# A change to a kernel

A Trainium2 kernel in Tile. Each change is traced through the code before it is run; then its result is given, and at the end why.

## The inputs

From the reference program:

~~~python
D_MODEL = 1024
BATCH = 1
SEQ = 2048
DEPTH = 1
N_MEM = 256
CONV_WIDTH = D_MODEL // 2
CONV_KERNEL = 31
RET_WIDTH = D_MODEL - CONV_WIDTH
RET_HEADS = 4
RET_HEAD_DIM = RET_WIDTH // RET_HEADS
RET_CHUNK = 128
ROPE_BASE = 10000.0
IN_COLS = 2 * CONV_WIDTH + 4 * RET_WIDTH
SPLITS = (CONV_WIDTH, 2 * CONV_WIDTH, 2 * CONV_WIDTH + RET_WIDTH,
          2 * CONV_WIDTH + 2 * RET_WIDTH, 2 * CONV_WIDTH + 3 * RET_WIDTH)
XATTN_HEADS = 4
XATTN_HEAD_DIM = D_MODEL // XATTN_HEADS
D_FF = 4 * D_MODEL
LN_EPS = 1e-5
DN_ALPHA = (2.0 * DEPTH) ** 0.25
DN_BETA = (8.0 * DEPTH) ** -0.25
kernel_name = "deepnorm_conformer_retention_hybrid"
_first_inputs = setup_inputs
_narrow_inputs = setup_inputs
~~~

The reference program's inputs, by name, type and shape:

~~~text
x: float32 [1, 2048, 1024]
mem: float32 [1, 256, 1024]
w_in: float32 [1, 1024, 3072]
conv_w: float32 [1, 31, 512]
conv_b: float32 [1, 512]
conv_ln_g: float32 [1, 512]
conv_ln_b: float32 [1, 512]
ret_gn_g: float32 [1, 512]
ret_gn_b: float32 [1, 512]
w_out: float32 [1, 1024, 1024]
ln1_g: float32 [1, 1024]
ln1_b: float32 [1, 1024]
w_xq: float32 [1, 1024, 1024]
w_xk: float32 [1, 1024, 1024]
w_xv: float32 [1, 1024, 1024]
w_xo: float32 [1, 1024, 1024]
ln2_g: float32 [1, 1024]
ln2_b: float32 [1, 1024]
w_up: float32 [1, 1024, 4096]
w_down: float32 [1, 4096, 1024]
ln3_g: float32 [1, 1024]
ln3_b: float32 [1, 1024]
~~~

## The kernel

This version passes the check below. Parts that the changes do not touch are left out, as marked.

~~~python
import math
from contextlib import ExitStack
import numpy as np
import concourse.bass as bass
import concourse.tile as tile
from concourse import mybir
from concourse.masks import make_identity
from concourse._compat import with_exitstack
F32 = mybir.dt.float32
F32R = mybir.dt.float32r
AF = mybir.ActivationFunctionType
ALU = mybir.AluOpType
PSUM = bass.MemoryType.PSUM
P = 128
D = 1024
S = 2048
KT = D // P
T = 1024
NH = S // T
CW = 512
TAPS = 31
HEADS = 4
HD = 128
NMEM = 256
XH = 4
DFF = 4096
FT = DFF // P
EPS = 1e-5
ALPHA = 2.0 ** 0.25
BUFS = {"X": 16, "Ya": 10, "Yb": 6, "Z": 8, "R": 4, "B": 2, "Ha": 2, "Hb": 3, "Hc": 3}
@with_exitstack
def hybrid_layer(ctx: ExitStack, tc: tile.TileContext, a: dict, out: bass.AP):
    nc = tc.nc
    pe, dve, act, pool, sp = nc.tensor, nc.vector, nc.scalar, nc.gpsimd, nc.sync
    scratch = ctx.enter_context(tc.tile_pool(name="scratch", bufs=1, space=bass.MemoryType.DRAM))
    cu_d = scratch.tile([4, P, S], F32, name="cu_d")
    rt_d = scratch.tile([4, P, S], F32, name="rt_d")
    x1_d = scratch.tile([S, D], F32, name="x1_d")
    x2_d = scratch.tile([S, D], F32, name="x2_d")
    const = ctx.enter_context(tc.tile_pool(name="const", bufs=1))
    small = ctx.enter_context(tc.tile_pool(name="small", bufs=4))
    slots = ctx.enter_context(tc.tile_pool(name="slots", bufs=1))
    psum = ctx.enter_context(tc.tile_pool(name="psum", bufs=1, space=PSUM))
    def sb(tag, shape, name, dtype=F32):
        return slots.tile(shape, dtype, name=name, tag=tag, bufs=BUFS[tag])
    def pp(name, cols=512):
        return psum.tile([P, cols], F32, name=name, tag="p", bufs=3)
    def pt_(name):
        return psum.tile([P, 512], F32, name=name, tag="t", bufs=1)
    def psm(name, cols=512):
        return psum.tile([P, cols], F32, name=name, tag="s", bufs=2)
    def pw(name):
        return psum.tile([P, 1024], F32, name=name, tag="w", bufs=1)
    last_load = [None]
    def follow(ins, other):
        tc.add_manual_dep(ins.ins, other.ins.name,
                          mybir.DependencyInfo(mybir.DependencyClass.NoSync, mybir.DependencyReason.DATA),
                          reason="load order")
    def load(dst, src):
        i = sp.dma_start(dst, src)
        if last_load[0] is not None:
            follow(i, last_load[0])
        last_load[0] = i
        return i
    ident = const.tile([P, P], F32, name="ident")
    make_identity(nc, ident)
    eps_t = const.tile([P, 1], F32, name="eps_t")
    pool.memset(eps_t, EPS)
    mhalf = const.tile([P, 4], F32, name="mhalf")
    pool.memset(mhalf, -0.5)
    def passes(ps, lhi, llo, rhi, rlo, first, last):
        pe.matmul(ps, lhsT=lhi, rhs=rhi, start=first, stop=False)
        pe.matmul(ps, lhsT=lhi, rhs=rlo, start=False, stop=False)
        return pe.matmul(ps, lhsT=llo, rhs=rhi, start=False, stop=last)
    def lo_pool(lo, raw, hi):
        pool.tensor_tensor(lo, raw, hi.bitcast(F32), op=ALU.subtract)
    def lo_dve(lo, raw, hi):
        dve.tensor_tensor(lo, raw, hi.bitcast(F32), op=ALU.subtract)
    def mean_rstd(src, width):
        n = width // 512
        st = small.tile([P, 2, 6], F32, name="st", tag="st")
        for i in range(n):
            dve.bn_stats(st[:, i, :], src[:, i * 512:(i + 1) * 512])
        mv = small.tile([P, 2], F32, name="mv", tag="mv")
        dve.bn_aggr(mv, st[:, :n, :])
        rs = small.tile([P, 1], F32, name="rs", tag="rs")
        pool.tensor_tensor(rs, mv[:, 1:2], eps_t, op=ALU.add)
        pool.tensor_tensor(rs, rs, mhalf[:, :1], op=ALU.pow)
        return mv, rs
    def layer_norm(z, g, b, dst, fast=False):
        mv, rs = mean_rstd(z, D)
        if fast:
            for n in range(2):
                sl = slice(n * 512, (n + 1) * 512)
                dve.scalar_tensor_tensor(z[:, sl], z[:, sl], mv[:, 0:1], g[:, sl], op0=ALU.subtract, op1=ALU.mult)
                dve.scalar_tensor_tensor(z[:, sl], z[:, sl], rs, b[:, sl], op0=ALU.mult, op1=ALU.add)
                sp.dma_start(dst[:, sl], z[:, sl])
            return None
        nb = small.tile([P, 1], F32, name="nb", tag="nb")
        dve.scalar_tensor_tensor(nb, mv[:, 0:1], -1.0, rs, op0=ALU.mult, op1=ALU.mult)
        act.activation(z, z, AF.Identity, scale=rs, bias=nb)
        pool.tensor_tensor(z, z, g, op=ALU.mult)
        dve.tensor_tensor(z, z, b, op=ALU.add)
        return sp.dma_start(dst, z)
    convw = const.tile([P, 4, TAPS], F32, name="convw")
    convb = const.tile([P, 4], F32, name="convb")
    halo = const.tile([P, 4, TAPS - 1], F32, name="halo")
    mask = const.tile([P, P], F32, name="mask")
    vsc = const.tile([P, HEADS], F32, name="vsc")
    epsn = const.tile([P, HEADS], F32, name="epsn")
    gng = const.tile([P, HEADS], F32, name="gng")
    gnb = const.tile([P, HEADS], F32, name="gnb")
    def load_consts():
        load(convw, a["conv_w"])
        load(convb, a["conv_b"])
        load(mask, a["mask"])
        load(vsc, a["vsc"])
        load(epsn, a["epsn"])
        load(gng, a["ret_gn_g"])
        load(gnb, a["ret_gn_b"])
        dve.tensor_scalar(convw, convw, 0.5, None, op0=ALU.mult)
        dve.tensor_scalar(gng, gng, 0.5, None, op0=ALU.mult)
        dve.tensor_scalar(gnb, gnb, 0.5, None, op0=ALU.mult)
    pending = []
    def pump(n):
        for _ in range(min(n, len(pending))):
            pending.pop(0)()
    def queue_conv(h, c, u):
        state = {}
        def first():
            state["acc"] = pw("cacc")
            dve.tensor_scalar(state["acc"], u[:, 0:T], convw[:, c, 0:1], convb[:, c:c + 1],
                              op0=ALU.mult, op1=ALU.add)
        def tap(k):
            dve.scalar_tensor_tensor(state["acc"], u[:, k:k + T], convw[:, c, k:k + 1],
                                     state["acc"], op0=ALU.mult, op1=ALU.add)
        def last():
            tap(TAPS - 1)
            ev = sb("Z", [P, T], "cev")
            act.copy(ev, state["acc"])
            sp.dma_start(cu_d[c, :, h * T:(h + 1) * T], ev)
        pending.append(first)
        for k in range(1, TAPS - 1):
            pending.append(lambda k=k: tap(k))
        pending.append(last)
    def load_x(h, tb, k):
        raw = sb("R", [P, 2, 512], "xraw")
        t0 = h * T + tb * 512
        load(raw, a["xT"][:, k:k + 2, t0:t0 + 512])
        hi = sb("X", [P, 2, 512], "xhi", F32R)
        lo = sb("X", [P, 2, 512], "xlo", F32R)
        act.copy(hi, raw)
        lo_dve(lo, raw, hi)
        return hi, lo
    def load_w(g, k):
        raw = sb("R", [P, 2, 384], "wraw")
        load(raw, a["w_in"][g][:, k:k + 2, :])
        hi = sb("Ya" if k < 6 else "Yb", [P, 2, 384], "whi", F32R)
        lo = sb("Ya" if k < 4 else "Yb", [P, 2, 384], "wlo", F32R)
        act.copy(hi, raw)
        lo_pool(lo, raw, hi)
        return hi, lo
    cd = [(1.0 - 2.0 ** (-5 - i)) ** P for i in range(HEADS)]
    states = sb("Z", [P, 2, HEADS, P], "states")
    later = []
    def tick(mms, flush=False):
        while later:
            cur = later[:]
            later.clear()
            for fn in cur:
                nxt = fn(mms)
                if nxt is not None:
                    later.append(nxt)
            mms = None
            if not flush:
                break
    def behind(ins, mms, at):
        if mms:
            follow(ins, mms[min(at, len(mms) - 1)])
    def head_tile(h, hd, tt, xs, wg, sg, gn):
        xt = xs[tt // 4]
        tk = slice((tt % 4) * P, (tt % 4 + 1) * P)
        gi = h * (T // P) + tt
        aux = sb("Hc", [P, 4, P], "aux")
        sp.dma_start(aux[:, 0:2, :], a["rope"][gi])
        ps = pp("pjh", 384)
        mms = []
        for k in range(KT):
            xh, xl = xt[k // 2]
            wh, wl = wg[k // 2]
            mms.append(passes(ps, xh[:, k % 2, tk], xl[:, k % 2, tk], wh[:, k % 2, :], wl[:, k % 2, :], k == 0, k == KT - 1))
        qk4 = ps[:, 0:256].rearrange("p (g s d) -> p g s d", g=2, s=2)
        rab = sb("Ha", [P, 512], "rab")
        def v4(t):
            return t.rearrange("p (g s d) -> p g s d", g=2, s=2)
        def tab(i):
            return aux[:, i, :].rearrange("p (s d) -> p s d", s=2).unsqueeze(1).broadcast_to([P, 2, 2, 64])
        dve.tensor_tensor(v4(rab[:, 0:256]), qk4, tab(0), op=ALU.mult)
        dve.tensor_tensor(v4(rab[:, 256:512]), qk4[:, :, ::-1, :], tab(1), op=ALU.mult)
        vt = aux[:, 2, :]
        act.activation(vt, ps[:, 256:384], AF.Copy, scale=vsc[:, hd:hd + 1])
        qkb = sb("Hb", [P, 512], "qkb")
        qk, qkT = qkb[:, 0:256], qkb[:, 256:512]
        pool.tensor_tensor(qk, rab[:, 0:256], rab[:, 256:512], op=ALU.add)
        new, old = states[:, gi % 2, hd, :], states[:, (gi + 1) % 2, hd, :]
        sT = aux[:, 3, :]
        j = tt % 4
        if j == 0:
            gn["yr"] = sb("B", [P, 2, 512], "yr")
            gn["bst"] = small.tile([P, 4, 6], F32, name="bst", tag="bst")
            gn["mv"] = small.tile([P, 4, 2], F32, name="mv4", tag="mv4")
        yr, bst, mv4 = gn["yr"], gn["bst"], gn["mv"]
        ysb = yr[:, 0, :]
        def s1(mms):
            pt = pt_("pt")
            behind(pe.transpose(pt[:, 0:P], qk[:, 0:P], ident), mms, 4)
            pe.transpose(pt[:, P:2 * P], qk[:, P:2 * P], ident)
            act.copy(qkT, pt[:, 0:256])
            psW = psm("psW", P)
            behind(pe.matmul(psW, lhsT=qk[:, P:2 * P], rhs=vt, start=True, stop=True), mms, 5)
            if gi == 0:
                act.copy(new, psW)
            else:
                dve.scalar_tensor_tensor(new, old, cd[hd], psW, op0=ALU.mult, op1=ALU.add)
            psS = psm("psS", P)
            behind(pe.matmul(psS, lhsT=qkT[:, P:2 * P], rhs=qkT[:, 0:P], start=True, stop=True), mms, 7)
            dve.scalar_tensor_tensor(sT, psS, 1.0 / cd[hd], mask, op0=ALU.mult, op1=ALU.mult)
            return s2
        def s2(mms):
            psY = psm("psY", P)
            behind(pe.matmul(psY, lhsT=sT, rhs=vt, start=True, stop=gi == 0), mms, 2)
            if gi:
                pe.matmul(psY, lhsT=qkT[:, 0:P], rhs=old, start=False, stop=True)
            act.copy(ysb[:, j * P:(j + 1) * P], psY)
            dve.bn_stats(bst[:, j, :], ysb[:, j * P:(j + 1) * P])
            dve.bn_aggr(mv4[:, j, :], bst[:, j, :])
            if j < 3:
                return None
            rs4 = small.tile([P, 4], F32, name="rs4", tag="rs4")
            pool.tensor_tensor(rs4, mv4[:, :, 1], epsn[:, hd:hd + 1].broadcast_to([P, 4]), op=ALU.add)
            pool.tensor_tensor(rs4, rs4, mhalf, op=ALU.pow)
            for i in range(4):
                y = ysb[:, i * P:(i + 1) * P]
                dve.tensor_scalar(y, y, mv4[:, i, 0:1], rs4[:, i:i + 1], op0=ALU.subtract, op1=ALU.mult)
            return s3
        def s3(mms):
            pyt = pt_("pyt")
            for i in range(4):
                t = pe.transpose(pyt[:, i * P:(i + 1) * P], ysb[:, i * P:(i + 1) * P], ident)
                if i == 0:
                    behind(t, mms, 1)
            r = yr[:, 1, :]
            act.activation(r, pyt, AF.Identity, scale=gng[:, hd:hd + 1], bias=gnb[:, hd:hd + 1])
            tb = tt // 4
            pool.tensor_tensor(r, r, sg[:, tb * 512:(tb + 1) * 512], op=ALU.mult)
            t0 = h * T + tb * 512
            sp.dma_start(rt_d[hd, :, t0:t0 + 512], r)
        tick(mms)
        later.append(s1)
    KP = range(0, KT, 2)
    groups = [(h, c, part) for h in range(NH) for c in range(4) for part in range(2)]
    wq = {}
    def load_group(i):
        if i < len(groups):
            h, c, part = groups[i]
            wq[i] = [load_w(c + 4 * part, k) for k in KP]
    xs = [[], []]
    wq[0] = []
    for k in KP:
        xs[0].append(load_x(0, 0, k))
        wq[0].append(load_w(0, k))
    load_consts()
    xs[1] = [load_x(0, 1, k) for k in KP]
    load_group(1)
    nxs = None
    for gi, (h, c, part) in enumerate(groups):
        wg = wq.pop(gi)
        if part == 0:
            u = sb("Z", [P, TAPS - 1 + T], "u")
            if h == 0:
                pool.memset(u[:, :TAPS - 1], 0.0)
            else:
                pool.tensor_copy(u[:, :TAPS - 1], halo[:, c, :])
            sg = sb("Z", [P, T], "sg")
            for tb in range(2):
                ps = [pp("pj") for _ in range(3)]
                th = sb("Z", [P, 2, 512], "th")
                o = TAPS - 1 + tb * 512
                mms = []
                def proj(j, k):
                    wh, wl = wg[k // 2]
                    xh, xl = xs[tb][k // 2]
                    w = slice(j * P, (j + 1) * P)
                    mms.append(passes(ps[j], wh[:, k % 2, w], wl[:, k % 2, w], xh[:, k % 2, :], xl[:, k % 2, :],
                                      k == 0, k == KT - 1))
                if gi == 0 and tb == 0:
                    for k in range(KT):
                        for j in (1, 0, 2):
                            proj(j, k)
                else:
                    for j in (1, 0, 2):
                        for k in range(KT):
                            proj(j, k)
                act.activation(th[:, 0, :], ps[1], AF.Tanh, scale=0.5)
                dve.scalar_tensor_tensor(u[:, o:o + 512], th[:, 0, :], 1.0, ps[0], op0=ALU.add, op1=ALU.mult)
                act.activation(th[:, 1, :], ps[2], AF.Tanh, scale=0.5)
                dve.scalar_tensor_tensor(sg[:, tb * 512:(tb + 1) * 512], th[:, 1, :], 1.0, ps[2],
                                         op0=ALU.add, op1=ALU.mult)
                tick(mms)
                if tb == 0:
                    load_group(gi + 2)
                pump(8)
            if h + 1 < NH:
                pool.tensor_copy(halo[:, c, :], u[:, T:T + TAPS - 1])
            pump(TAPS)
            queue_conv(h, c, u)
        else:
            gn = {}
            for tt in range(T // P):
                head_tile(h, c, tt, xs, wg, sg, gn)
                if tt == 3 and c == 3 and h + 1 < NH:
                    nxs = [[load_x(h + 1, tb, k) for k in KP] for tb in range(2)]
                if tt == 3:
                    load_group(gi + 2)
                pump(2)
            if nxs is not None:
                xs, nxs = nxs, None
    wout = {}
    def load_out(k):
        raw = sb("R", [P, D], "worw")
        load(raw, a["w_out"][k])
        hi = sb("X", [P, D], "wohi", F32R)
        lo = sb("X", [P, D], "wolo", F32R)
        act.copy(hi, raw)
        (lo_pool if k % 2 else lo_dve)(lo, raw, hi)
        wout[k] = (hi, lo)
    def bcast(tag, names, width):
        t = sb(tag, [P, len(names), width], "bc_" + names[0])
        for i, n in enumerate(names):
            load(t[:, i, :], a[n].partition_broadcast(P))
        return [t[:, i, :] for i in range(len(names))]
    order = [4, 5, 6, 7, 0, 1, 2, 3]
    for k in order:
        load_out(k)
    clg, clb = bcast("Ya", ["conv_ln_g", "conv_ln_b"], CW)
    blk = {}
    ready = {}
    def prep_b(tt, mms=None):
        if tt % 2 == 0:
            t0 = tt * P
            for nm, src in (("c", cu_d), ("r", rt_d)):
                blk[nm] = sb("Ya", [P, 4, 256], nm + "blk")
                load(blk[nm], src[:, :, t0:t0 + 256].rearrange("c p t -> p c t"))
        cblk, rblk = blk["c"], blk["r"]
        tk = slice((tt % 2) * P, (tt % 2 + 1) * P)
        xr = sb("Z", [P, D], "xr")
        load(xr, a["x"][tt * P:(tt + 1) * P, :])
        hhi = sb("Yb", [P, KT, P], "hhi", F32R)
        hlo = sb("Yb", [P, KT, P], "hlo", F32R)
        act.copy(hhi[:, 4:8, :], rblk[:, :, tk])
        lo_pool(hlo[:, 4:8, :], rblk[:, :, tk], hhi[:, 4:8, :])
        pt = pt_("bt")
        for c in range(4):
            t = pe.transpose(pt[:, c * P:(c + 1) * P], cblk[:, c, tk], ident)
            if c == 0:
                behind(t, mms, 2)
        mv, rs = mean_rstd(pt, CW)
        z = sb("Ha", [P, CW], "z")
        dve.scalar_tensor_tensor(z, pt, mv[:, 0:1], clg, op0=ALU.subtract, op1=ALU.mult)
        dve.scalar_tensor_tensor(z, z, rs, clb, op0=ALU.mult, op1=ALU.add)
        th = sb("Hb", [P, CW], "thb")
        act.activation(th, z, AF.Tanh, scale=0.5)
        dve.scalar_tensor_tensor(z, th, 1.0, z, op0=ALU.add, op1=ALU.mult)
        ready[tt] = (xr, hhi, hlo, z)
    def prep_b2(tt, mms):
        xr, hhi, hlo, z = ready[tt]
        pb = psm("bt2")
        for c in range(4):
            t = pe.transpose(pb[:, c * P:(c + 1) * P], z[:, c * P:(c + 1) * P], ident)
            if c == 0:
                behind(t, mms, 5)
        h2 = hhi[:, 0:4, :].rearrange("p c t -> p (c t)")
        l2 = hlo[:, 0:4, :].rearrange("p c t -> p (c t)")
        act.mul(h2, pb, 0.5)
        dve.scalar_tensor_tensor(l2, pb, 0.5, h2.bitcast(F32), op0=ALU.mult, op1=ALU.subtract)
    def out_b(tt):
        xr, hhi, hlo, _ = ready.pop(tt)
        z1 = sb("Z", [P, D], "z1")
        for n in range(2):
            ps = pp("po")
            sl = slice(n * 512, (n + 1) * 512)
            mms = []
            for i, k in enumerate(order):
                whi, wlo = wout[k]
                mms.append(passes(ps, hhi[:, k, :], hlo[:, k, :], whi[:, sl], wlo[:, sl], i == 0, i == KT - 1))
            if n == 0 and tt + 2 < NT:
                prep_b(tt + 2, mms)
            if n == 0 and tt + 1 < NT and tt >= 1:
                prep_b2(tt + 1, mms)
            dve.scalar_tensor_tensor(z1[:, sl], xr[:, sl], ALPHA, ps, op0=ALU.mult, op1=ALU.add)
        layer_norm(z1, l1g, l1b, x1_d[tt * P:(tt + 1) * P, :])
    NT = S // P
    prep_b(0)
    tick(None, flush=True)
    prep_b2(0, None)
    prep_b(1)
    prep_b2(1, None)
    l1g, l1b = [bcast("B", [n], D)[0] for n in ("ln1_g", "ln1_b")]
    mem = []
    def load_mem():
        for k in range(0, KT, 4):
            raw = sb("R", [P, 4, NMEM], "mraw")
            load(raw, a["memT"][:, k:k + 4, :])
            hi = sb("Ya", [P, 4, NMEM], "mhi", F32R)
            lo = sb("Ya", [P, 4, NMEM], "mlo", F32R)
            act.copy(hi, raw)
            lo_pool(lo, raw, hi)
            mem.append((hi, lo))
    def load_c(w, i, dve_lo):
        raw = sb("R", [P, D], "craw")
        load(raw, a[w][i])
        hi = sb("Yb", [P, D], "chi", F32R)
        lo = sb("Yb", [P, D], "clo", F32R)
        act.copy(hi, raw)
        (lo_dve if dve_lo else lo_pool)(lo, raw, hi)
        return hi, lo
    cw = []
    for tt in range(NT):
        out_b(tt)
        pump(6)
        if tt == 6:
            pump(len(pending))
        if tt == NT - 4:
            load_mem()
            cw.append(load_c("w_xk", 0, False))
    kvT = {}
    for nm, w in (("k", "w_xk"), ("v", "w_xv")):
        tl = []
        for ct in range(KT):
# ... lines 440 to 444 left out
                tl.append((sb("Z", [P, 4, NMEM], "thi", F32R), sb("Z", [P, 4, NMEM], "tlo", F32R)))
# ... lines 446 to 455 left out
    for hd in range(XH):
# ... lines 457 to 473 left out
    def vo_tile(name):
        i = 2 * len(vo) + (name == "vol")
        return sb("Ya" if i < 10 else "Yb", [P, D], name, F32R)
    vh = [[("Ha", "Ha"), ("Hb", "Hc")], [("Hb", "Hb"), ("Hc", "Hc")]]
    for hd in range(XH):
# ... lines 479 to 488 left out
        for n in range(2):
# ... lines 490 to 498 left out
            for mt in range(2):
# ... lines 500 to 505 left out
                act.copy(outs[mt][0][:, sl], ps)
                lo_dve(outs[mt][1][:, sl], ps, outs[mt][0][:, sl])
    stage = {}
    probs = {}
    def d_in(tt, mms):
        xr = sb("Z", [P, D], "xd")
        load(xr, x1_d[tt * P:(tt + 1) * P, :])
        hi = sb("R", [P, KT, P], "dhi", F32R)
        lo = sb("R", [P, KT, P], "dlo", F32R)
        for g in range(2):
            pt = (pt_ if g else psm)("dt")
            for c in range(4):
                o = (g * 4 + c) * P
                t = pe.transpose(pt[:, c * P:(c + 1) * P], xr[:, o:o + P], ident)
                if c == 0:
                    behind(t, mms, 4 * g)
            hs = hi[:, g * 4:(g + 1) * 4, :].rearrange("p c t -> p (c t)")
            act.copy(hs, pt)
            lo_dve(lo[:, g * 4:(g + 1) * 4, :].rearrange("p c t -> p (c t)"), pt, hs)
        stage[tt] = (xr, hi, lo)
    def d_score(tt, n, ps):
        xr, hi, lo = stage[tt]
        mms = []
        sl = slice(n * 512, (n + 1) * 512)
        for k in range(KT):
            qh, ql = qk_t[k // 2, n]
            mms.append(passes(ps[:, sl], hi[:, k, :], lo[:, k, :], qh[:, k % 2, :], ql[:, k % 2, :],
                              k == 0, k == KT - 1))
        return mms
    def d_soft(tt, n, ps, pr, mx, sm):
        sl = slice(n * 512, (n + 1) * 512)
        h2 = slice(2 * n, 2 * n + 2)
        dve.tensor_reduce(mx[:, h2], ps[:, sl].rearrange("p (h m) -> p h m", h=2), op=ALU.max,
                          axis=mybir.AxisListType.X)
        dve.tensor_scalar(mx[:, h2], mx[:, h2], -1.0 / 16.0, None, op0=ALU.mult)
        for i in range(2):
            hd = 2 * n + i
            ms = slice(hd * NMEM, (hd + 1) * NMEM)
            act.activation(pr[:, ms], ps[:, ms], AF.Exp, scale=1.0 / 16.0,
                           bias=mx[:, hd:hd + 1], accum_out=sm[:, hd:hd + 1])
        dve.reciprocal(sm[:, h2], sm[:, h2])
        for i in range(2):
            hd = 2 * n + i
            ms = slice(hd * NMEM, (hd + 1) * NMEM)
            dve.tensor_scalar(pr[:, ms], pr[:, ms], sm[:, hd:hd + 1], None, op0=ALU.mult)
    ph = [[("Ha", "Ha"), ("Hb", "Hb")], [("Hb", "Hc"), ("Hc", "Hc")]]
    def d_probs(tt, mms):
        pr = probs[tt]
        parts = []
        for g in range(2):
            pt = (psm if g else pt_)("dp")
            for c in range(4):
                o = (g * 4 + c) * P
                t = pe.transpose(pt[:, c * P:(c + 1) * P], pr[:, o:o + P], ident)
                if c == 0:
                    behind(t, mms, 4 * g)
            ta, tb_ = ph[tt % 2][g]
            hi = sb(ta, [P, 512], "phi", F32R)
            lo = sb(tb_, [P, 512], "plo", F32R)
            act.copy(hi, pt)
            lo_dve(lo, pt, hi)
            parts.append((hi, lo))
        probs[tt] = parts
    def d_out(tt):
        xr = stage.pop(tt)[0]
        parts = probs.pop(tt)
        z2 = sb("Z", [P, D], "z2")
        for n in range(2):
            ps = pp("po")
            sl = slice(n * 512, (n + 1) * 512)
            for k in range(KT):
                hi, lo = parts[k // 4]
                c = slice((k % 4) * P, (k % 4 + 1) * P)
                passes(ps, hi[:, c], lo[:, c], vo[k][0][:, sl], vo[k][1][:, sl], k == 0, k == KT - 1)
            dve.scalar_tensor_tensor(z2[:, sl], xr[:, sl], ALPHA, ps, op0=ALU.mult, op1=ALU.add)
        return layer_norm(z2, l2g, l2b, x2_d[tt * P:(tt + 1) * P, :])
    d_in(0, None)
    d_in(1, None)
    l2g, l2b = [bcast("B", [n], D)[0] for n in ("ln2_g", "ln2_b")]
    stores = {}
    for tt in range(NT + 1):
        if tt < NT:
            pr = sb("Z", [P, D], "pr")
            sm = small.tile([P, XH], F32, name="sm", tag="sm")
            mx = small.tile([P, XH], F32, name="mx", tag="mx")
            ps = pw("psc")
            mm0 = d_score(tt, 0, ps)
            d_soft(tt, 0, ps, pr, mx, sm)
            if tt >= 1:
                d_probs(tt - 1, mm0)
            mm1 = d_score(tt, 1, ps)
            d_soft(tt, 1, ps, pr, mx, sm)
            probs[tt] = pr
            if tt + 2 < NT:
                d_in(tt + 2, mm1)
        else:
            d_probs(tt - 1, None)
        if tt >= 1:
            stores[tt - 1] = d_out(tt - 1)
    blocks = [[0, 1]] + [list(range(f, f + 3)) for f in range(2, FT, 3)]
    xT = {}
    first_load = [True]
    def eload(dst, src):
        i = load(dst, src)
        if first_load[0]:
            follow(i, stores[NT - 3])
            first_load[0] = False
    def prep(h, tb):
        tl = [(sb("X", [P, 2, 512], "ehi", F32R), sb("X", [P, 2, 512], "elo", F32R)) for _ in KP]
        for i in range(0, 4, 2):
# ... lines 616 to 621 left out
            for kp in range(KT // 2):
                pt = (psm if kp % 2 else pt_)("et")
                p3 = pt.rearrange("p (c t) -> p c t", c=2)
                for c in range(2):
                    for j in range(2):
                        o = (2 * kp + c) * P
                        pe.transpose(p3[:, c, j * P:(j + 1) * P], xr[j][:, o:o + P], ident)
                hs = tl[kp][0][:, :, i * P:(i + 2) * P]
                act.copy(hs, p3)
                lo_dve(tl[kp][1][:, :, i * P:(i + 2) * P], p3, hs)
        xT[h, tb] = tl
    hT = {}
    upw = {}
    def load_up(h, f, tag="Ya"):
        raw = sb("R", [P, D], "uraw")
        eload(raw, a["w_up"][f])
        hi = sb(tag, [P, KT, P], "uhi", F32R)
        lo = sb(tag, [P, KT, P], "ulo", F32R)
        h2, l2 = hi.rearrange("p k m -> p (k m)"), lo.rearrange("p k m -> p (k m)")
        act.copy(h2, raw)
        lo_pool(l2, raw, h2)
        upw[h, f] = (hi, lo)
    def up(h, f, slot):
        hi, lo = upw.pop((h, f))
# ... lines 646 to 652 left out
        for tb in range(2):
# ... lines 654 to 666 left out
    def load_down(h, f):
        raw = sb("R", [P, D], "nraw")
        eload(raw, a["w_down"][f])
        hi = sb("Ya", [P, D], "nhi", F32R)
        lo = sb("Ya", [P, D], "nlo", F32R)
        act.copy(hi, raw)
        lo_pool(lo, raw, hi)
        wdn[h, f] = (hi, lo)
    acc = {}
    def load_acc(h):
        for tt in range(8):
            t0 = h * T + tt * P
            acc[h, tt] = sb("Z", [P, D], "acc")
            i = sp.dma_start(acc[h, tt], x2_d[t0:t0 + P, :])
            follow(i, stores[NT - 1])
    def down(h, fs, first, last):
        for tt in range(8):
            z = acc[h, tt]
# ... lines 685 to 700 left out
    NB = len(blocks)
    seq = [(h, f, i) for h in range(NH) for fs in blocks for i, f in enumerate(fs)]
# ... lines 703 to 749 left out
_ORDER = ["x", "xT", "memT", "w_in", "conv_w", "conv_b", "conv_ln_g", "conv_ln_b", "ret_gn_g", "ret_gn_b",
          "w_out", "ln1_g", "ln1_b", "w_xq", "w_xk", "w_xv", "w_xo", "ln2_g", "ln2_b", "w_up", "w_down",
          "ln3_g", "ln3_b", "rope", "mask", "vsc", "epsn"]
def kernel(**inputs):
# ... lines 754 to 756 left out
    def tiles(w, cols):
        return w.reshape(KT, P, -1, cols).transpose(2, 1, 0, 3)
    w_in = v["w_in"][0].reshape(KT, P, 6, 4, P)
    groups = [w_in[:, :, [0, 1, 5], c] for c in range(4)] + [w_in[:, :, [2, 3, 4], c] for c in range(4)]
# ... lines 761 to 782 left out
    for n in _ORDER:
        arr = np.ascontiguousarray(lay[n])
        arrays[f"in_{n}_dram"] = arr
        aps[n] = nc.dram_tensor(f"in_{n}_dram", arr.shape, mybir.dt.from_np(arr.dtype), kind="ExternalInput").ap()
    out = nc.dram_tensor("out_0_dram", (S, D), F32, kind="ExternalOutput").ap()
# ... lines 788 to 792 left out
~~~

## The check

Each version is built for the chip and then run in the instruction-level simulator with its race detector on. The run must end, and the outputs must be finite and agree with the reference within bounds. A version can fail by a data race, a semaphore race, a deadlock, NaN or inf, wrong values, a read of memory that it has not written, or a refusal by the build. The simulator fills memory that was never written with NaN and refuses most reads of bytes that still belong to an earlier tile. Tile gives a tile its slot at its first write; tiles of one tag take their slots in the order in which the code first writes them, while other ready work may be reordered; a deadlock over slots is found when the kernel is built.

## Change 1, to the kernel above

~~~diff
--- before.py
+++ after.py
@@ -68,10 +68,29 @@
     pool.memset(eps_t, EPS)
     mhalf = const.tile([P, 4], F32, name="mhalf")
     pool.memset(mhalf, -0.5)
+    pe_last = [None]
+    pinned = [False]
+    def pin(ins):
+        if pinned[0]:
+            if pe_last[0] is not None:
+                follow(ins, pe_last[0])
+            pe_last[0] = ins
+    def matmul(ps, lhsT, rhs, start, stop):
+        pin(pe.matmul(ps, lhsT=lhsT, rhs=rhs, start=start, stop=stop))
+    def transpose(dst, src):
+        pin(pe.transpose(dst, src, ident))
     def passes(ps, lhi, llo, rhi, rlo, first, last):
-        pe.matmul(ps, lhsT=lhi, rhs=rhi, start=first, stop=False)
-        pe.matmul(ps, lhsT=lhi, rhs=rlo, start=False, stop=False)
-        return pe.matmul(ps, lhsT=llo, rhs=rhi, start=False, stop=last)
+        matmul(ps, lhi, rhi, first, False)
+        matmul(ps, lhi, rlo, False, False)
+        matmul(ps, llo, rhi, False, last)
+    def run(units, hooks):
+        hooks = sorted(hooks, key=lambda q: q[0])
+        for i, unit in enumerate(units):
+            while hooks and hooks[0][0] <= i:
+                hooks.pop(0)[1]()
+            unit()
+        for _, fn in hooks:
+            fn()
     def lo_pool(lo, raw, hi):
         pool.tensor_tensor(lo, raw, hi.bitcast(F32), op=ALU.subtract)
     def lo_dve(lo, raw, hi):
@@ -163,32 +182,22 @@
     cd = [(1.0 - 2.0 ** (-5 - i)) ** P for i in range(HEADS)]
     states = sb("Z", [P, 2, HEADS, P], "states")
     later = []
-    def tick(mms, flush=False):
-        while later:
-            cur = later[:]
-            later.clear()
-            for fn in cur:
-                nxt = fn(mms)
-                if nxt is not None:
-                    later.append(nxt)
-            mms = None
-            if not flush:
-                break
-    def behind(ins, mms, at):
-        if mms:
-            follow(ins, mms[min(at, len(mms) - 1)])
-    def head_tile(h, hd, tt, xs, wg, sg, gn):
+    def stages():
+        cur = later[:]
+        later.clear()
+        return cur
+    def head_tile(h, hd, tt, xs, wg, sg, gn, extra):
         xt = xs[tt // 4]
         tk = slice((tt % 4) * P, (tt % 4 + 1) * P)
         gi = h * (T // P) + tt
         aux = sb("Hc", [P, 4, P], "aux")
         sp.dma_start(aux[:, 0:2, :], a["rope"][gi])
         ps = pp("pjh", 384)
-        mms = []
-        for k in range(KT):
+        def unit(k):
             xh, xl = xt[k // 2]
             wh, wl = wg[k // 2]
-            mms.append(passes(ps, xh[:, k % 2, tk], xl[:, k % 2, tk], wh[:, k % 2, :], wl[:, k % 2, :], k == 0, k == KT - 1))
+            passes(ps, xh[:, k % 2, tk], xl[:, k % 2, tk], wh[:, k % 2, :], wl[:, k % 2, :], k == 0, k == KT - 1)
+        run([lambda k=k: unit(k) for k in range(KT)], stages() + extra)
         qk4 = ps[:, 0:256].rearrange("p (g s d) -> p g s d", g=2, s=2)
         rab = sb("Ha", [P, 512], "rab")
         def v4(t):
@@ -211,120 +220,52 @@
             gn["mv"] = small.tile([P, 4, 2], F32, name="mv4", tag="mv4")
         yr, bst, mv4 = gn["yr"], gn["bst"], gn["mv"]
         ysb = yr[:, 0, :]
-        def s1(mms):
+        def s1():
             pt = pt_("pt")
-            behind(pe.transpose(pt[:, 0:P], qk[:, 0:P], ident), mms, 4)
-            pe.transpose(pt[:, P:2 * P], qk[:, P:2 * P], ident)
+            transpose(pt[:, 0:P], qk[:, 0:P])
+            transpose(pt[:, P:2 * P], qk[:, P:2 * P])
             act.copy(qkT, pt[:, 0:256])
             psW = psm("psW", P)
-            behind(pe.matmul(psW, lhsT=qk[:, P:2 * P], rhs=vt, start=True, stop=True), mms, 5)
+            matmul(psW, qk[:, P:2 * P], vt, True, True)
             if gi == 0:
                 act.copy(new, psW)
             else:
                 dve.scalar_tensor_tensor(new, old, cd[hd], psW, op0=ALU.mult, op1=ALU.add)
+        def s2():
             psS = psm("psS", P)
-            behind(pe.matmul(psS, lhsT=qkT[:, P:2 * P], rhs=qkT[:, 0:P], start=True, stop=True), mms, 7)
+            matmul(psS, qkT[:, P:2 * P], qkT[:, 0:P], True, True)
             dve.scalar_tensor_tensor(sT, psS, 1.0 / cd[hd], mask, op0=ALU.mult, op1=ALU.mult)
-            return s2
-        def s2(mms):
+            later.append((2, s3))
+        def s3():
             psY = psm("psY", P)
-            behind(pe.matmul(psY, lhsT=sT, rhs=vt, start=True, stop=gi == 0), mms, 2)
+            matmul(psY, sT, vt, True, gi == 0)
             if gi:
-                pe.matmul(psY, lhsT=qkT[:, 0:P], rhs=old, start=False, stop=True)
+                matmul(psY, qkT[:, 0:P], old, False, True)
             act.copy(ysb[:, j * P:(j + 1) * P], psY)
             dve.bn_stats(bst[:, j, :], ysb[:, j * P:(j + 1) * P])
             dve.bn_aggr(mv4[:, j, :], bst[:, j, :])
             if j < 3:
-                return None
+                return
             rs4 = small.tile([P, 4], F32, name="rs4", tag="rs4")
             pool.tensor_tensor(rs4, mv4[:, :, 1], epsn[:, hd:hd + 1].broadcast_to([P, 4]), op=ALU.add)
             pool.tensor_tensor(rs4, rs4, mhalf, op=ALU.pow)
             for i in range(4):
                 y = ysb[:, i * P:(i + 1) * P]
                 dve.tensor_scalar(y, y, mv4[:, i, 0:1], rs4[:, i:i + 1], op0=ALU.subtract, op1=ALU.mult)
-            return s3
-        def s3(mms):
+            later.append((6, s4))
+        def s4():
             pyt = pt_("pyt")
             for i in range(4):
-                t = pe.transpose(pyt[:, i * P:(i + 1) * P], ysb[:, i * P:(i + 1) * P], ident)
-                if i == 0:
-                    behind(t, mms, 1)
+                transpose(pyt[:, i * P:(i + 1) * P], ysb[:, i * P:(i + 1) * P])
             r = yr[:, 1, :]
             act.activation(r, pyt, AF.Identity, scale=gng[:, hd:hd + 1], bias=gnb[:, hd:hd + 1])
             tb = tt // 4
             pool.tensor_tensor(r, r, sg[:, tb * 512:(tb + 1) * 512], op=ALU.mult)
             t0 = h * T + tb * 512
             sp.dma_start(rt_d[hd, :, t0:t0 + 512], r)
-        tick(mms)
-        later.append(s1)
-    KP = range(0, KT, 2)
-    groups = [(h, c, part) for h in range(NH) for c in range(4) for part in range(2)]
-    wq = {}
-    def load_group(i):
-        if i < len(groups):
-            h, c, part = groups[i]
-            wq[i] = [load_w(c + 4 * part, k) for k in KP]
-    xs = [[], []]
-    wq[0] = []
-    for k in KP:
-        xs[0].append(load_x(0, 0, k))
-        wq[0].append(load_w(0, k))
-    load_consts()
-    xs[1] = [load_x(0, 1, k) for k in KP]
-    load_group(1)
-    nxs = None
-    for gi, (h, c, part) in enumerate(groups):
-        wg = wq.pop(gi)
-        if part == 0:
-            u = sb("Z", [P, TAPS - 1 + T], "u")
-            if h == 0:
-                pool.memset(u[:, :TAPS - 1], 0.0)
-            else:
-                pool.tensor_copy(u[:, :TAPS - 1], halo[:, c, :])
-            sg = sb("Z", [P, T], "sg")
-            for tb in range(2):
-                ps = [pp("pj") for _ in range(3)]
-                th = sb("Z", [P, 2, 512], "th")
-                o = TAPS - 1 + tb * 512
-                mms = []
-                def proj(j, k):
-                    wh, wl = wg[k // 2]
-                    xh, xl = xs[tb][k // 2]
-                    w = slice(j * P, (j + 1) * P)
-                    mms.append(passes(ps[j], wh[:, k % 2, w], wl[:, k % 2, w], xh[:, k % 2, :], xl[:, k % 2, :],
-                                      k == 0, k == KT - 1))
-                if gi == 0 and tb == 0:
-                    for k in range(KT):
-                        for j in (1, 0, 2):
-                            proj(j, k)
-                else:
-                    for j in (1, 0, 2):
-                        for k in range(KT):
-                            proj(j, k)
-                act.activation(th[:, 0, :], ps[1], AF.Tanh, scale=0.5)
-                dve.scalar_tensor_tensor(u[:, o:o + 512], th[:, 0, :], 1.0, ps[0], op0=ALU.add, op1=ALU.mult)
-                act.activation(th[:, 1, :], ps[2], AF.Tanh, scale=0.5)
-                dve.scalar_tensor_tensor(sg[:, tb * 512:(tb + 1) * 512], th[:, 1, :], 1.0, ps[2],
-                                         op0=ALU.add, op1=ALU.mult)
-                tick(mms)
-                if tb == 0:
-                    load_group(gi + 2)
-                pump(8)
-            if h + 1 < NH:
-                pool.tensor_copy(halo[:, c, :], u[:, T:T + TAPS - 1])
-            pump(TAPS)
-            queue_conv(h, c, u)
-        else:
-            gn = {}
-            for tt in range(T // P):
-                head_tile(h, c, tt, xs, wg, sg, gn)
-                if tt == 3 and c == 3 and h + 1 < NH:
-                    nxs = [[load_x(h + 1, tb, k) for k in KP] for tb in range(2)]
-                if tt == 3:
-                    load_group(gi + 2)
-                pump(2)
-            if nxs is not None:
-                xs, nxs = nxs, None
+        later.append((4, s1))
+        later.append((8, s2))
+    NT = S // P
     wout = {}
     def load_out(k):
         raw = sb("R", [P, D], "worw")
@@ -340,30 +281,27 @@
             load(t[:, i, :], a[n].partition_broadcast(P))
         return [t[:, i, :] for i in range(len(names))]
     order = [4, 5, 6, 7, 0, 1, 2, 3]
-    for k in order:
-        load_out(k)
-    clg, clb = bcast("Ya", ["conv_ln_g", "conv_ln_b"], CW)
     blk = {}
     ready = {}
-    def prep_b(tt, mms=None):
+    clgb = []
+    def load_b(tt):
         if tt % 2 == 0:
             t0 = tt * P
             for nm, src in (("c", cu_d), ("r", rt_d)):
-                blk[nm] = sb("Ya", [P, 4, 256], nm + "blk")
-                load(blk[nm], src[:, :, t0:t0 + 256].rearrange("c p t -> p c t"))
-        cblk, rblk = blk["c"], blk["r"]
-        tk = slice((tt % 2) * P, (tt % 2 + 1) * P)
+                blk[nm, tt] = blk[nm, tt + 1] = sb("Ya", [P, 4, 256], nm + "blk")
+                load(blk[nm, tt], src[:, :, t0:t0 + 256].rearrange("c p t -> p c t"))
         xr = sb("Z", [P, D], "xr")
         load(xr, a["x"][tt * P:(tt + 1) * P, :])
+        ready[tt] = [xr]
+    def prep_b(tt):
+        cblk, rblk = blk.pop(("c", tt)), blk.pop(("r", tt))
+        clg, clb = clgb
+        tk = slice((tt % 2) * P, (tt % 2 + 1) * P)
+        pt = pt_("bt")
+        for c in range(4):
+            transpose(pt[:, c * P:(c + 1) * P], cblk[:, c, tk])
         hhi = sb("Yb", [P, KT, P], "hhi", F32R)
         hlo = sb("Yb", [P, KT, P], "hlo", F32R)
-        act.copy(hhi[:, 4:8, :], rblk[:, :, tk])
-        lo_pool(hlo[:, 4:8, :], rblk[:, :, tk], hhi[:, 4:8, :])
-        pt = pt_("bt")
-        for c in range(4):
-            t = pe.transpose(pt[:, c * P:(c + 1) * P], cblk[:, c, tk], ident)
-            if c == 0:
-                behind(t, mms, 2)
         mv, rs = mean_rstd(pt, CW)
         z = sb("Ha", [P, CW], "z")
         dve.scalar_tensor_tensor(z, pt, mv[:, 0:1], clg, op0=ALU.subtract, op1=ALU.mult)
@@ -371,41 +309,45 @@
         th = sb("Hb", [P, CW], "thb")
         act.activation(th, z, AF.Tanh, scale=0.5)
         dve.scalar_tensor_tensor(z, th, 1.0, z, op0=ALU.add, op1=ALU.mult)
-        ready[tt] = (xr, hhi, hlo, z)
-    def prep_b2(tt, mms):
+        act.copy(hhi[:, 4:8, :], rblk[:, :, tk])
+        lo_pool(hlo[:, 4:8, :], rblk[:, :, tk], hhi[:, 4:8, :])
+        ready[tt] += [hhi, hlo, z]
+    def prep_b2(tt):
         xr, hhi, hlo, z = ready[tt]
         pb = psm("bt2")
         for c in range(4):
-            t = pe.transpose(pb[:, c * P:(c + 1) * P], z[:, c * P:(c + 1) * P], ident)
-            if c == 0:
-                behind(t, mms, 5)
+            transpose(pb[:, c * P:(c + 1) * P], z[:, c * P:(c + 1) * P])
         h2 = hhi[:, 0:4, :].rearrange("p c t -> p (c t)")
         l2 = hlo[:, 0:4, :].rearrange("p c t -> p (c t)")
         act.mul(h2, pb, 0.5)
         dve.scalar_tensor_tensor(l2, pb, 0.5, h2.bitcast(F32), op0=ALU.mult, op1=ALU.subtract)
-    def out_b(tt):
+    def out_b(tt, hooks):
         xr, hhi, hlo, _ = ready.pop(tt)
         z1 = sb("Z", [P, D], "z1")
-        for n in range(2):
-            ps = pp("po")
+        ps = [pp("po") for _ in range(2)]
+        def unit(n, i):
             sl = slice(n * 512, (n + 1) * 512)
-            mms = []
-            for i, k in enumerate(order):
-                whi, wlo = wout[k]
-                mms.append(passes(ps, hhi[:, k, :], hlo[:, k, :], whi[:, sl], wlo[:, sl], i == 0, i == KT - 1))
-            if n == 0 and tt + 2 < NT:
-                prep_b(tt + 2, mms)
-            if n == 0 and tt + 1 < NT and tt >= 1:
-                prep_b2(tt + 1, mms)
-            dve.scalar_tensor_tensor(z1[:, sl], xr[:, sl], ALPHA, ps, op0=ALU.mult, op1=ALU.add)
+            k = order[i]
+            whi, wlo = wout[k]
+            passes(ps[n], hhi[:, k, :], hlo[:, k, :], whi[:, sl], wlo[:, sl], i == 0, i == KT - 1)
+            if i == KT - 1:
+                dve.scalar_tensor_tensor(z1[:, sl], xr[:, sl], ALPHA, ps[n], op0=ALU.mult, op1=ALU.add)
+        if tt == 0:
+            seq = [(n, i) for q in range(2) for n in range(2) for i in range(4 * q, 4 * q + 4)]
+        else:
+            seq = [(n, i) for n in range(2) for i in range(KT)]
+        run([lambda q=q: unit(*q) for q in seq], hooks)
         layer_norm(z1, l1g, l1b, x1_d[tt * P:(tt + 1) * P, :])
-    NT = S // P
-    prep_b(0)
-    tick(None, flush=True)
-    prep_b2(0, None)
-    prep_b(1)
-    prep_b2(1, None)
-    l1g, l1b = [bcast("B", [n], D)[0] for n in ("ln1_g", "ln1_b")]
+    def start_b():
+        for k in order[:4]:
+            load_out(k)
+        clgb.extend(bcast("Ya", ["conv_ln_g", "conv_ln_b"], CW))
+        load_b(0)
+        load_b(1)
+        for k in order[4:]:
+            load_out(k)
+    def tail_hooks(tt):
+        return {5: [(5, lambda: prep_b(0))], 7: [(1, lambda: prep_b2(0))]}.get(tt, [])
     mem = []
     def load_mem():
         for k in range(0, KT, 4):
@@ -424,15 +366,95 @@
         act.copy(hi, raw)
         (lo_dve if dve_lo else lo_pool)(lo, raw, hi)
         return hi, lo
+    KP = range(0, KT, 2)
+    groups = [(h, c, part) for h in range(NH) for c in range(4) for part in range(2)]
+    wq = {}
+    def load_group(i):
+        if i < len(groups):
+            h, c, part = groups[i]
+            wq[i] = [load_w(c + 4 * part, k) for k in KP]
+    xs = [[], []]
+    wq[0] = []
+    for k in KP:
+        xs[0].append(load_x(0, 0, k))
+        wq[0].append(load_w(0, k))
+    load_consts()
+    xs[1] = [load_x(0, 1, k) for k in KP]
+    load_group(1)
+    nxs = None
+    pinned[0] = True
+    for gi, (h, c, part) in enumerate(groups):
+        wg = wq.pop(gi)
+        if part == 0:
+            u = sb("Z", [P, TAPS - 1 + T], "u")
+            if h == 0:
+                pool.memset(u[:, :TAPS - 1], 0.0)
+            else:
+                pool.tensor_copy(u[:, :TAPS - 1], halo[:, c, :])
+            sg = sb("Z", [P, T], "sg")
+            for tb in range(2):
+                ps = [pp("pj") for _ in range(3)]
+                th = sb("Z", [P, 2, 512], "th")
+                o = TAPS - 1 + tb * 512
+                def proj(j, k):
+                    wh, wl = wg[k // 2]
+                    xh, xl = xs[tb][k // 2]
+                    w = slice(j * P, (j + 1) * P)
+                    passes(ps[j], wh[:, k % 2, w], wl[:, k % 2, w], xh[:, k % 2, :], xl[:, k % 2, :],
+                           k == 0, k == KT - 1)
+                if gi == 0 and tb == 0:
+                    seq = [(j, k) for k in range(KT) for j in (1, 0, 2)]
+                else:
+                    seq = [(j, k) for j in (1, 0, 2) for k in range(KT)]
+                run([lambda q=q: proj(*q) for q in seq], stages())
+                act.activation(th[:, 0, :], ps[1], AF.Tanh, scale=0.5)
+                dve.scalar_tensor_tensor(u[:, o:o + 512], th[:, 0, :], 1.0, ps[0], op0=ALU.add, op1=ALU.mult)
+                act.activation(th[:, 1, :], ps[2], AF.Tanh, scale=0.5)
+                dve.scalar_tensor_tensor(sg[:, tb * 512:(tb + 1) * 512], th[:, 1, :], 1.0, ps[2],
+                                         op0=ALU.add, op1=ALU.mult)
+                if tb == 0:
+                    load_group(gi + 2)
+                pump(8)
+            if h + 1 < NH:
+                pool.tensor_copy(halo[:, c, :], u[:, T:T + TAPS - 1])
+            pump(TAPS)
+            queue_conv(h, c, u)
+        else:
+            gn = {}
+            for tt in range(T // P):
+                last = h == NH - 1 and c == 3
+                head_tile(h, c, tt, xs, wg, sg, gn, tail_hooks(tt) if last else [])
+                if last and tt == 4:
+                    start_b()
+                if tt == 3 and c == 3 and h + 1 < NH:
+                    nxs = [[load_x(h + 1, tb, k) for k in KP] for tb in range(2)]
+                if tt == 3:
+                    load_group(gi + 2)
+                pump(2)
+            if nxs is not None:
+                xs, nxs = nxs, None
     cw = []
     for tt in range(NT):
-        out_b(tt)
+        hooks = stages()
+        if tt + 2 < NT:
+            load_b(tt + 2)
+        if tt == 0:
+            hooks = [(n - n // 3, fn) for n, fn in hooks]
+            hooks += [(n, lambda: [fn() for _, fn in stages()]) for n in (10, 15)]
+            l1g, l1b = [bcast("B", [n], D)[0] for n in ("ln1_g", "ln1_b")]
+            hooks.append((1, lambda: prep_b(1)))
+        if tt + 2 < NT:
+            hooks.append((2 if tt else 12, lambda tt=tt: prep_b(tt + 2)))
+        if tt + 1 < NT:
+            hooks.append((9, lambda tt=tt: prep_b2(tt + 1)))
+        out_b(tt, hooks)
         pump(6)
         if tt == 6:
             pump(len(pending))
         if tt == NT - 4:
             load_mem()
             cw.append(load_c("w_xk", 0, False))
+    pinned[0] = False
     kvT = {}
     for nm, w in (("k", "w_xk"), ("v", "w_xv")):
         tl = []
@@ -507,31 +529,28 @@
                 lo_dve(outs[mt][1][:, sl], ps, outs[mt][0][:, sl])
     stage = {}
     probs = {}
-    def d_in(tt, mms):
+    def d_load(tt):
         xr = sb("Z", [P, D], "xd")
         load(xr, x1_d[tt * P:(tt + 1) * P, :])
         hi = sb("R", [P, KT, P], "dhi", F32R)
         lo = sb("R", [P, KT, P], "dlo", F32R)
-        for g in range(2):
-            pt = (pt_ if g else psm)("dt")
-            for c in range(4):
-                o = (g * 4 + c) * P
-                t = pe.transpose(pt[:, c * P:(c + 1) * P], xr[:, o:o + P], ident)
-                if c == 0:
-                    behind(t, mms, 4 * g)
-            hs = hi[:, g * 4:(g + 1) * 4, :].rearrange("p c t -> p (c t)")
-            act.copy(hs, pt)
-            lo_dve(lo[:, g * 4:(g + 1) * 4, :].rearrange("p c t -> p (c t)"), pt, hs)
         stage[tt] = (xr, hi, lo)
-    def d_score(tt, n, ps):
+    def d_in(tt, g):
         xr, hi, lo = stage[tt]
-        mms = []
+        pt = (pt_ if g else psm)("dt")
+        for c in range(4):
+            o = (g * 4 + c) * P
+            transpose(pt[:, c * P:(c + 1) * P], xr[:, o:o + P])
+        hs = hi[:, g * 4:(g + 1) * 4, :].rearrange("p c t -> p (c t)")
+        act.copy(hs, pt)
+        lo_dve(lo[:, g * 4:(g + 1) * 4, :].rearrange("p c t -> p (c t)"), pt, hs)
+    def d_score(tt, n, ps, hooks):
+        xr, hi, lo = stage[tt]
         sl = slice(n * 512, (n + 1) * 512)
-        for k in range(KT):
+        def unit(k):
             qh, ql = qk_t[k // 2, n]
-            mms.append(passes(ps[:, sl], hi[:, k, :], lo[:, k, :], qh[:, k % 2, :], ql[:, k % 2, :],
-                              k == 0, k == KT - 1))
-        return mms
+            passes(ps[:, sl], hi[:, k, :], lo[:, k, :], qh[:, k % 2, :], ql[:, k % 2, :], k == 0, k == KT - 1)
+        run([lambda k=k: unit(k) for k in range(KT)], hooks)
     def d_soft(tt, n, ps, pr, mx, sm):
         sl = slice(n * 512, (n + 1) * 512)
         h2 = slice(2 * n, 2 * n + 2)
@@ -549,26 +568,21 @@
             ms = slice(hd * NMEM, (hd + 1) * NMEM)
             dve.tensor_scalar(pr[:, ms], pr[:, ms], sm[:, hd:hd + 1], None, op0=ALU.mult)
     ph = [[("Ha", "Ha"), ("Hb", "Hb")], [("Hb", "Hc"), ("Hc", "Hc")]]
-    def d_probs(tt, mms):
-        pr = probs[tt]
-        parts = []
-        for g in range(2):
-            pt = (psm if g else pt_)("dp")
-            for c in range(4):
-                o = (g * 4 + c) * P
-                t = pe.transpose(pt[:, c * P:(c + 1) * P], pr[:, o:o + P], ident)
-                if c == 0:
-                    behind(t, mms, 4 * g)
-            ta, tb_ = ph[tt % 2][g]
-            hi = sb(ta, [P, 512], "phi", F32R)
-            lo = sb(tb_, [P, 512], "plo", F32R)
-            act.copy(hi, pt)
-            lo_dve(lo, pt, hi)
-            parts.append((hi, lo))
-        probs[tt] = parts
+    def d_probs(tt, g):
+        pr, parts = probs[tt]
+        pt = (psm if g else pt_)("dp")
+        for c in range(4):
+            o = (g * 4 + c) * P
+            transpose(pt[:, c * P:(c + 1) * P], pr[:, o:o + P])
+        ta, tb_ = ph[tt % 2][g]
+        hi = sb(ta, [P, 512], "phi", F32R)
+        lo = sb(tb_, [P, 512], "plo", F32R)
+        act.copy(hi, pt)
+        lo_dve(lo, pt, hi)
+        parts.append((hi, lo))
     def d_out(tt):
         xr = stage.pop(tt)[0]
-        parts = probs.pop(tt)
+        parts = probs.pop(tt)[1]
         z2 = sb("Z", [P, D], "z2")
         for n in range(2):
             ps = pp("po")
@@ -579,29 +593,34 @@
                 passes(ps, hi[:, c], lo[:, c], vo[k][0][:, sl], vo[k][1][:, sl], k == 0, k == KT - 1)
             dve.scalar_tensor_tensor(z2[:, sl], xr[:, sl], ALPHA, ps, op0=ALU.mult, op1=ALU.add)
         return layer_norm(z2, l2g, l2b, x2_d[tt * P:(tt + 1) * P, :])
-    d_in(0, None)
-    d_in(1, None)
+    for tt in range(2):
+        d_load(tt)
+        for g in range(2):
+            d_in(tt, g)
     l2g, l2b = [bcast("B", [n], D)[0] for n in ("ln2_g", "ln2_b")]
     stores = {}
+    pinned[0] = True
     for tt in range(NT + 1):
+        ph0 = [(3, lambda: d_probs(tt - 1, 0)), (5, lambda: d_probs(tt - 1, 1))] if tt else []
         if tt < NT:
             pr = sb("Z", [P, D], "pr")
             sm = small.tile([P, XH], F32, name="sm", tag="sm")
             mx = small.tile([P, XH], F32, name="mx", tag="mx")
             ps = pw("psc")
-            mm0 = d_score(tt, 0, ps)
+            d_score(tt, 0, ps, ph0)
             d_soft(tt, 0, ps, pr, mx, sm)
-            if tt >= 1:
-                d_probs(tt - 1, mm0)
-            mm1 = d_score(tt, 1, ps)
+            hooks = []
+            if tt + 2 < NT:
+                d_load(tt + 2)
+                hooks = [(3, lambda: d_in(tt + 2, 0)), (5, lambda: d_in(tt + 2, 1))]
+            d_score(tt, 1, ps, hooks)
             d_soft(tt, 1, ps, pr, mx, sm)
-            probs[tt] = pr
-            if tt + 2 < NT:
-                d_in(tt + 2, mm1)
+            probs[tt] = (pr, [])
         else:
-            d_probs(tt - 1, None)
+            run([], ph0)
         if tt >= 1:
             stores[tt - 1] = d_out(tt - 1)
+    pinned[0] = False
     blocks = [[0, 1]] + [list(range(f, f + 3)) for f in range(2, FT, 3)]
     xT = {}
     first_load = [True]
@@ -625,7 +644,7 @@
                 for c in range(2):
                     for j in range(2):
                         o = (2 * kp + c) * P
-                        pe.transpose(p3[:, c, j * P:(j + 1) * P], xr[j][:, o:o + P], ident)
+                        transpose(p3[:, c, j * P:(j + 1) * P], xr[j][:, o:o + P])
                 hs = tl[kp][0][:, :, i * P:(i + 2) * P]
                 act.copy(hs, p3)
                 lo_dve(tl[kp][1][:, :, i * P:(i + 2) * P], p3, hs)
~~~

### Trace

1. Hunks in order.
   - `pin`, `matmul`, `transpose`, `run`: every TensorE instruction traced while `pinned[0]` is true gets a NoSync edge to the previous one. `passes` returns nothing.
   - `stages`, `head_tile`: `tick`/`behind` become hooks at unit indices; s1 splits into s1 and s2, the old s2 and s3 become s3 and s4. Touches Ha, Hb, Hc, B and PSUM t, s, p.
   - `load_b`/`prep_b`/`prep_b2`/`out_b`: loads split from compute; touches Ya, Yb, Z, Ha, Hb.
   - `start_b`, `tail_hooks`: w_out and block loads begin inside the last head group.
   - Main loops: moved, pinned on, ln1 loads (tag B) placed at tt=0.
   - `d_load`/`d_in`/`d_probs`: split by half; touches R, Z, Ha, Hb, Hc, PSUM t and s.
   - `prep`: `transpose` in place of `pe.transpose`, unpinned there.

2. The pin itself. `follow(ins, pe_last[0])` takes the same kind of handle that `behind` took, and only TensorE instructions are chained. The chain is code order, so a data edge that points backwards in code cannot close a loop with it. A loop needs a slot wait: a tile first written in code before the old owner's last access, with that access in turn behind that first write, for example behind a pinned instruction that needs the new tile or a load chained behind it. The remaining steps look for that.

3. Hooks in `head_tile`. After tile tt, `later` holds s3(tt-1), s1(tt), s2(tt) at 2, 4, 8. With eight units, hook 8 runs in the trailing `for _, fn in hooks` loop. s2 appends s3 for the next call, and s3 at j=3 appends s4 at 6.
   Could s1 overwrite the state s3 still needs? s3(tt-1) reads `states[:, tt % 2]`, and s1(tt) writes that same half. Both run in `head_tile(tt+1)`, s3 at unit 2 and s1 at unit 4, so the read is traced first and Tile orders the write after it. In the tail the numbers become 2 and 3, in the same order.

4. Slots in the head loop.
   - Hb: at the write of qkb(tt), qkb(tt-1) is live and qkb(tt-2) ended at unit 2, so two of three.
   - Hc: aux(tt) beside aux(tt-1) and aux(tt-2), three of three; aux(tt-3) ended one tile earlier.
   - B: yr of tt 4..7 is first written by s3(4) in `head_tile(6)` at unit 2, s4(3) runs at unit 6, two of two.
   - PSUM t has one slot: s1, then possibly bt, then pyt. Each is evacuated by operations that need no later matmul.

5. `start_b` after tt=4 of the last group (h=1, c=3). X holds 16; `xs[0]` served tt 0..3, so its 8 are free, and the first four `load_out` calls take 8. The other four need `xs[1]`, live until tt=7. Do they block something tt 5..7 needs? Their raws take the four R slots the first four freed. The blocked first writes are the ScalarE copies and the GpSimd or VectorE subtracts of X tiles; no matmul of tt 5..7 reads X tiles of w_out. Those loads also come after `load_b(0)` and `load_b(1)` in the load chain, so the chain does not hold the blocks back.
   - Ya: group 15 holds 5; clgb makes 6, two blocks 8, `load_b(2)` 10 of 10. No group 16 exists.
   - Yb: group 15 holds 3, hhi/hlo(0) make 5 of 6.
   - Z: states, u, sg, xr0, xr1: 5 of 8.

6. Is the data of `load_b(0)` written by then? It reads columns 0..255 of `cu_d` and `rt_d`, which belong to h=0; those stores were traced in earlier groups. For h=1, `load_b(8)` runs at tt=6. The last convolution has 31 entries: 16 pumped in group 15, then 6, 6 and the final 3 by tt=2. The last s4 runs in `out_b(0)`; `load_b(12)` is called at tt=10. All writers are traced before their readers.

7. `prep_b(0)` at tt=5, unit 5: z takes one Ha and lives to `prep_b2(0)` at tt=7, unit 1. rab5 and rab6 pass through the other Ha slot. thb beside qkb(4) fits Hb.

8. `out_b(0)`. Incoming stages are s3(6), s1(7), s2(7) at 2, 4, 8, remapped to 2, 3, 6. Sorted: prep_b(1) at 1, s3(6) at 2, s1(7) at 3, s2(7) at 6, prep_b2(1) at 9, s3(7) at 10, prep_b(2) at 12, s4(7) at 15. The two `stages()` lambdas drain exactly s3(7), then s4(7), so `later` ends empty.
   Units 0..7 use `order[:4]` (w_out 4..7, and hhi rows 4..7 written in `prep_b(0)`), for both n. Units 8..15 use w_out 0..3, whose X slots come free after tt=7, earlier in the PE chain. The two interleaved accumulations sit in separate p tiles, hence separate banks; the Trainium skill's PSUM page states that a starting matmul clears written-bits within its own bank only.

9. Tag B at this point. l1g takes the slot of the earlier yr; l1b must wait for the later yr, released by the s4(7) store at hook 15. l1b is in the load chain, so every later `load` waits too. Does a matmul before hook 15 need such a load? prep_b(2) at 12 needs the blocks of `load_b(2)`, which the loop calls before `bcast("B", ...)`. The next chained load is xr of `load_b(3)`, at tt=1. The s4 store is an unchained `sp.dma_start`. No loop closes. l1g and l1b are first used in `layer_norm` after all units.

10. Steady phase B, tt=1: z(2) and z(3) are both live in Ha, two of two; prep_b2(2) at 9 ends z(2) before prep_b(4) at tt=2. Yb holds pairs 1, 2, 3: six of six.
   At tt=12, chi and clo join pairs 13 and 14, so hhi(15), traced at tt=13 unit 2, must wait for pair 13, released after unit 15. Does a pinned instruction of `out_b(13)` need hhi(15)? Its transposes write `pt`, evacuated by the statistics and z, not by hhi. prep_b2(15) comes at tt=14. It closes.
   Ya at tt=12: clgb, two blocks and four memory tiles, 7 of 10.

11. Phase D. At hook 3 of `d_score(tt, 1)`, `d_in(tt+2, 0)` writes a new R tile while stages tt and tt+1 hold all four, and units 3..7 still read stage tt. The ScalarE copy waits for unit 7; does unit 3 wait for that copy? The transposes need an s slot, last owned by `d_in(tt+1, 0)`, whose R slot came free at the end of `d_score(tt-1, 1)`. At hook 5 the t slot was owned by `d_probs(tt-1, 0)`, whose evacuation goes to Ha or Hb tiles freed by `d_out(tt-3)`. Neither needs R of tt+2, so PE reaches unit 7 and R frees.
   Z: xd(tt-1) to xd(tt+2), pr(tt), z2 and one store in flight make 7 of 8.
   The trip tt=16 runs `run([], ph0)`, whose trailing loop executes both probs halves before `d_out(15)`; the lambdas read the current tt.

12. Names. `NT` is set before `start_b` and `out_b` are called; `clgb` is filled at tt=4 before prep_b(0) at tt=5; `blk` carries keys tt and tt+1 and each is popped once; `ready[tt]` has four entries when unpacked. Lines 440 to 505, 616 to 666 and 685 to 749 are partly left out, so their use of removed helpers cannot be read; the diff changes nothing in them.

13. Weighing. No printed line reads early or closes a slot loop. The riskiest new access is l1b's slot wait inside the pinned `out_b(0)`, closed by `load_b(tt + 2)` standing ahead of `bcast("B", ...)`; next is the R wait in `d_in`, closed because the t and s slots do not depend on it. The forecast is that the version passes, with a slot deadlock as the remaining risk.

Verdict before the run: it passes the check (chance of passing: 83 in 100).

### Result

The version passed the check.

## Why change 1 passed

A near version deadlocked:

~~~text
DeadlockException: Deadlock detected!
Tile bc_ln1_b_5630 (needed by I-5631, InstDMACopy from kernel.py::60) is waiting for a slot of tag 'B' of pool 'slots' (bufs=2); all of that tag's slots are held by bc_ln1_g_5628, yr_5361.
If the tiles on a line above must be live at the same time, raise bufs= for their tag or give some of them another tag.
  line 804, in kernel: with tile.TileContext(nc) as tc:
~~~

From that version to this one:

~~~diff
--- before.py
+++ after.py
@@ -439,8 +439,11 @@
         if tt + 2 < NT:
             load_b(tt + 2)
-            hooks.append((2 if tt else 12, lambda tt=tt: prep_b(tt + 2)))
         if tt == 0:
+            hooks = [(n - n // 3, fn) for n, fn in hooks]
+            hooks += [(n, lambda: [fn() for _, fn in stages()]) for n in (10, 15)]
             l1g, l1b = [bcast("B", [n], D)[0] for n in ("ln1_g", "ln1_b")]
             hooks.append((1, lambda: prep_b(1)))
+        if tt + 2 < NT:
+            hooks.append((2 if tt else 12, lambda tt=tt: prep_b(tt + 2)))
         if tt + 1 < NT:
             hooks.append((9, lambda tt=tt: prep_b2(tt + 1)))
~~~

The weakest place is `l1b` in tag B, `"B": 2`. `l1g` takes one slot; the other belongs to the `yr` of the last four head tiles, whose last reads are in s4(7). `l1b` is loaded through `load`, so every later `load` follows it.

This version adds `hooks += [(n, lambda: [fn() for _, fn in stages()]) for n in (10, 15)]`. It runs s3(7) at unit 10 and s4(7) at unit 15 of `out_b(0)`. The PE work before that needs no load behind `l1b`: `prep_b(2)` at 12 reads blocks of `load_b(2)`, called before `bcast("B", ...)`. So `yr` is released and `l1b` loads.

The near version lacked that line. s3(7) then waited in `later` for `out_b(1)`, and s4(7) for unit 6 of `out_b(2)`. `prep_b(4)` stands at unit 2 there, and its transposes read blocks of `load_b(4)`, chained behind `l1b`. Pinned order puts s4(7) after them, which closes the loop. The message names `bc_ln1_b_5630` waiting, with slots held by `bc_ln1_g_5628` and `yr_5361`; the rest of the loop is likely, read from code. The rule comes from code and message: a slot's release must not stand, in pinned order, behind work needing a load chained after the waiter. Moving the `prep_b` hook below the remap keeps its 12 from becoming 8.

The trace in hindsight. Step 9 decided it, with step 8's placing of s3(7) at 10 and s4(7) at 15. Step 13 is false in "closed by `load_b(tt + 2)` standing ahead of `bcast("B", ...)`": the near version has that order too and deadlocked; the drain at 10 and 15 is also needed. Step 11 is false in "Ha or Hb tiles": for odd tiles `ph[1][0]` is `("Hb", "Hc")`, so the low part goes to Hc; the release by `d_out(tt-3)` still holds. The other counts recount correctly. Step 12 is false in "the diff changes nothing in them": the last hunk turns `pe.transpose` into `transpose` in `prep`, a printed line within 616 to 666; the left-out lines are untouched. Step 12 rested on left-out lines for the removed helpers; the pass settles that, along with the slot doubts in steps 5, 10 and 11 for the build and simulator. Chip behaviour is not run.

To carry over. When TensorE order is pinned and loads are chained, check for each load waiting on a slot that the old tile's last reader stands, in pinned order, before the first matmul or transpose needing any load chained behind it.
